# A change to a kernel

A Trainium2 kernel in Tile. Each change is traced through the code before it is run; then its result is given, and at the end why.

## The reference

~~~python
import numpy as np
def setup_inputs():
    return {
        "x": np.random.randn(8192, 8192).astype(np.float32),
        "shift": 100,
    }
def reference(x: np.ndarray, shift: int) -> np.ndarray:
    return np.roll(x, shift, axis=1)
import numpy as _np_drawn
_drawn = setup_inputs
def setup_inputs():
    _np_drawn.random.seed(242627970)
    return _drawn()
~~~

## The kernel

This version passes the check below.

~~~python
from contextlib import ExitStack
import concourse.bass as bass
import concourse.tile as tile
from concourse import bass_utils, mybir
from concourse._compat import with_exitstack
@with_exitstack
def kernel_body(
    ctx: ExitStack,
    tc: tile.TileContext,
    x: bass.AP,
    shift: int,
    out: bass.AP,
):
    nc = tc.nc
    n_rows, n_cols = x.shape
    s = shift % n_cols
    a = -(-s // 128) * 128
    g = a - s
    P = nc.NUM_PARTITIONS
    rings = [nc.sync, nc.scalar]
    Q = 4
    G = P * Q
    n_groups = n_rows // G
    if a == 0 or a > 512:
        for i in range(n_groups):
            r = slice(i * G, (i + 1) * G)
            rings[i % 2].dma_start(out=out[r, s:], in_=x[r, :n_cols - s])
            if s > 0:
                nc.gpsimd.dma_start(out=out[r, :s], in_=x[r, n_cols - s:])
        return
    n_staged = 4
    n_copied = n_groups - n_staged
    xt = x.rearrange("(k p q) c -> k p q c", q=Q, p=P)
    ot = out.rearrange("(k p q) c -> k p q c", q=Q, p=P)
    xm = x.rearrange("(c e j) w -> c j e w", e=16, j=4)
    om = out.rearrange("(c e j) w -> c j e w", e=16, j=4)
    def copy(c, j, lo, hi):
        return lambda ring: ring.dma_start(out=om[c, j, :, lo:hi], in_=xm[c, j, :, lo - s:hi - s])
    blocks = n_copied * G // 64
    mid = (a + n_cols) // 256 * 128
    copies = []
    for c in range(blocks):
        parts = ((a, mid), (mid, n_cols)) if c >= blocks - 2 else ((a, n_cols),)
        for j in range(4):
            copies += [(copy(c, j, lo, hi), hi - lo) for lo, hi in parts]
    stage = ctx.enter_context(tc.tile_pool(name="stage", bufs=1)).tile([P, Q, n_cols], x.dtype)
    W = 2048
    def load(k, q, lo):
        hi = min(lo + W, n_cols - s)
        return lambda ring: ring.dma_start(out=stage[:, q, lo + s:hi + s], in_=xt[k, :, q, lo:hi])
    def wrap(k):
        return lambda ring: ring.dma_start(out=stage[:, :, :s], in_=xt[k, :, :, n_cols - s:])
    def store(k, q, lo):
        return lambda ring: ring.dma_start(out=ot[k, :, q, lo:lo + W], in_=stage[:, q, lo:lo + W])
    phases = []
    for k in range(n_copied, n_groups):
        spots = [(q, lo) for q in range(Q) for lo in range(0, n_cols, W)]
        phases.append([wrap(k)] + [load(k, *at) for at in spots])
        phases.append([store(k, *at) for at in spots])
    total = sum(w for _, w in copies)
    issued, done, todo = 0, 0, list(copies)
    for n, side in enumerate(phases):
        begin, end = total * n / len(phases), total * (n + 1) / len(phases)
        for i, move in enumerate(side):
            move(rings[issued % 2])
            issued += 1
            upto = begin + (end - begin) * (i + 1) / len(side)
            while todo and done < upto:
                one, w = todo.pop(0)
                one(rings[issued % 2])
                issued += 1
                done += w
    reads = ctx.enter_context(tc.tile_pool(name="reads", bufs=n_copied))
    heads = ctx.enter_context(tc.tile_pool(name="heads", bufs=n_copied))
    tiles = []
    for k in range(n_copied):
        t = reads.tile([P, Q - 1, a], x.dtype)
        h = heads.tile([P, Q, a], x.dtype)
        lead = bass.AP(tensor=x.tensor, offset=(k * G + 1) * n_cols - s,
                       ap=[[Q * n_cols, P], [n_cols, Q - 1], [1, a]])
        nc.gpsimd.dma_start(out=t[:], in_=lead, single_packet=True)
        nc.gpsimd.dma_start(out=h[:, Q - 1, :s], in_=xt[k, :, Q - 1, n_cols - s:], single_packet=True)
        nc.vector.tensor_copy(h[:, :Q - 1, :s], t[:, :, :s])
        if g > 0:
            nc.gpsimd.dma_start(out=h[:, 0, s:], in_=xt[k, :, 0, :g], single_packet=True)
            nc.vector.tensor_copy(h[:, 1:, s:], t[:, :, s:])
        tiles.append(h)
    for k, h in enumerate(tiles):
        nc.gpsimd.dma_start(out=ot[k, :, :, :a], in_=h[:], single_packet=True)
_INS = ['x', 'shift']
_OUTS = [((8192, 8192), 'float32')]
_NUMBERS = {'shift': 100}
def kernel(**inputs):
    import numpy as _np
    import concourse.bacc as _bacc
    import concourse.tile as _tile
    from concourse import mybir as _mybir
    from concourse.bass_utils import run_bass_kernel_spmd as _run
    nc = _bacc.Bacc("TRN2", target_bir_lowering=False, num_devices=1)
    arrays, args = {}, []
    for name in _INS:
        if name in _NUMBERS:
            args.append(_NUMBERS[name])
            continue
        a = _np.ascontiguousarray(inputs[name])
        if a.dtype.kind in "iu":
            a = a.astype(_np.int64)
        arrays[f"in_{name}_dram"] = a
        args.append(nc.dram_tensor(f"in_{name}_dram", a.shape, _mybir.dt.from_np(a.dtype), kind="ExternalInput").ap())
    for i, (shape, dtype) in enumerate(_OUTS):
        dt = _mybir.dt.from_np(_np.dtype(dtype))
        args.append(nc.dram_tensor(f"out_{i}_dram", shape, dt, kind="ExternalOutput").ap())
    with _tile.TileContext(nc) as tc:
        kernel_body(tc, *args)
    r = _run(nc, [arrays], core_ids=[0])
    got = tuple(r.results[0][f"out_{i}_dram"] for i in range(len(_OUTS)))
    return got[0]
~~~

## The check

Each version is built for the chip and then run in the instruction-level simulator with its race detector on. The run must end, and the outputs must be finite and agree with the reference within bounds. A version can fail by a data race, a semaphore race, a deadlock, NaN or inf, wrong values, a read of memory that it has not written, or a refusal by the build. The simulator fills memory that was never written with NaN and refuses most reads of bytes that still belong to an earlier tile. Tile gives a tile its slot at its first write; tiles of one tag take their slots in the order in which the code first writes them, while other ready work may be reordered; a deadlock over slots is found when the kernel is built. The race detector takes semaphore waits and drains, with what follows from them, as order. Queue order serves between TensorE's matmuls and transposes, except in the row-tile case below; on another engine it does not order a compute instruction's write after an earlier compute instruction's read, whatever the distance. It also counts as data races, when nothing orders them, two engines on one PSUM bank and 32-partition quadrant, reads included; two matmuls from different row tiles of one tiling mode into one bank and quadrant; and two Pool instructions in which different Q7 cores both read or both write the same 16 partitions, the cores being counted from each operand's start partition. A wait on an engine's compute instruction covers its earlier compute instructions. Most reads of SBUF or PSUM bytes last written under another tensor's name are refused, padding included.

## Change 1, to the kernel above

~~~diff
--- before.py
+++ after.py
@@ -18,62 +18,26 @@
     g = a - s
     P = nc.NUM_PARTITIONS
     rings = [nc.sync, nc.scalar]
-    Q = 4
-    G = P * Q
-    n_groups = n_rows // G
     if a == 0 or a > 512:
-        for i in range(n_groups):
-            r = slice(i * G, (i + 1) * G)
+        for i in range(16):
+            r = slice(i * n_rows // 16, (i + 1) * n_rows // 16)
             rings[i % 2].dma_start(out=out[r, s:], in_=x[r, :n_cols - s])
             if s > 0:
                 nc.gpsimd.dma_start(out=out[r, :s], in_=x[r, n_cols - s:])
         return
-    n_staged = 4
-    n_copied = n_groups - n_staged
+    Q = 4
+    G = P * Q
+    n_st = n_rows // G
     xt = x.rearrange("(k p q) c -> k p q c", q=Q, p=P)
     ot = out.rearrange("(k p q) c -> k p q c", q=Q, p=P)
-    xm = x.rearrange("(c e j) w -> c j e w", e=16, j=4)
-    om = out.rearrange("(c e j) w -> c j e w", e=16, j=4)
-    def copy(c, j, lo, hi):
-        return lambda ring: ring.dma_start(out=om[c, j, :, lo:hi], in_=xm[c, j, :, lo - s:hi - s])
-    blocks = n_copied * G // 64
-    mid = (a + n_cols) // 256 * 128
-    copies = []
-    for c in range(blocks):
-        parts = ((a, mid), (mid, n_cols)) if c >= blocks - 2 else ((a, n_cols),)
-        for j in range(4):
-            copies += [(copy(c, j, lo, hi), hi - lo) for lo, hi in parts]
-    stage = ctx.enter_context(tc.tile_pool(name="stage", bufs=1)).tile([P, Q, n_cols], x.dtype)
-    W = 2048
-    def load(k, q, lo):
-        hi = min(lo + W, n_cols - s)
-        return lambda ring: ring.dma_start(out=stage[:, q, lo + s:hi + s], in_=xt[k, :, q, lo:hi])
-    def wrap(k):
-        return lambda ring: ring.dma_start(out=stage[:, :, :s], in_=xt[k, :, :, n_cols - s:])
-    def store(k, q, lo):
-        return lambda ring: ring.dma_start(out=ot[k, :, q, lo:lo + W], in_=stage[:, q, lo:lo + W])
-    phases = []
-    for k in range(n_copied, n_groups):
-        spots = [(q, lo) for q in range(Q) for lo in range(0, n_cols, W)]
-        phases.append([wrap(k)] + [load(k, *at) for at in spots])
-        phases.append([store(k, *at) for at in spots])
-    total = sum(w for _, w in copies)
-    issued, done, todo = 0, 0, list(copies)
-    for n, side in enumerate(phases):
-        begin, end = total * n / len(phases), total * (n + 1) / len(phases)
-        for i, move in enumerate(side):
-            move(rings[issued % 2])
-            issued += 1
-            upto = begin + (end - begin) * (i + 1) / len(side)
-            while todo and done < upto:
-                one, w = todo.pop(0)
-                one(rings[issued % 2])
-                issued += 1
-                done += w
-    reads = ctx.enter_context(tc.tile_pool(name="reads", bufs=n_copied))
-    heads = ctx.enter_context(tc.tile_pool(name="heads", bufs=n_copied))
-    tiles = []
-    for k in range(n_copied):
+    def piece(ring, row, lo, n):
+        o = row * n_cols + lo
+        dst = bass.AP(tensor=out.tensor, offset=o, ap=[[4 * n_cols, 16], [1, n]])
+        src = bass.AP(tensor=x.tensor, offset=o - s, ap=[[4 * n_cols, 16], [1, n]])
+        ring.dma_start(out=dst, in_=src)
+    reads = ctx.enter_context(tc.tile_pool(name="reads", bufs=n_st))
+    heads = ctx.enter_context(tc.tile_pool(name="heads", bufs=n_st))
+    def read_heads(k):
         t = reads.tile([P, Q - 1, a], x.dtype)
         h = heads.tile([P, Q, a], x.dtype)
         lead = bass.AP(tensor=x.tensor, offset=(k * G + 1) * n_cols - s,
@@ -84,9 +48,23 @@
         if g > 0:
             nc.gpsimd.dma_start(out=h[:, 0, s:], in_=xt[k, :, 0, :g], single_packet=True)
             nc.vector.tensor_copy(h[:, 1:, s:], t[:, :, s:])
-        tiles.append(h)
-    for k, h in enumerate(tiles):
-        nc.gpsimd.dma_start(out=ot[k, :, :, :a], in_=h[:], single_packet=True)
+        return h
+    per = G // 64
+    whole = n_st - 1
+    mid = (a + n_cols) // 256 * 128
+    tiles = [read_heads(k) for k in range(n_st)]
+    for c in range(n_rows // 64):
+        if c < whole * per:
+            for i, ring in enumerate(rings):
+                piece(ring, c * 64 + 2 * i, a, 2 * n_cols - a)
+        else:
+            parts = ((a, mid), (mid, n_cols)) if c >= n_rows // 64 - 4 and a < mid else ((a, n_cols),)
+            for j in range(4):
+                for lo, hi in parts:
+                    piece(rings[j % 2], c * 64 + j, lo, hi - lo)
+    nc.gpsimd.dma_start(out=ot[whole, :, :, :a], in_=tiles[whole][:], single_packet=True)
+    for k in range(whole):
+        nc.gpsimd.dma_start(out=ot[k, :, :, :a], in_=tiles[k][:], single_packet=True)
 _INS = ['x', 'shift']
 _OUTS = [((8192, 8192), 'float32')]
 _NUMBERS = {'shift': 100}
~~~

### Trace

1. The diff, in order.
   - Fallback branch: row slices become `i * n_rows // 16`; `Q`, `G` and the group count (`n_st`) move below it.
   - The `stage` pool, `load`/`wrap`/`store`, `copies` and the phase loop go.
   - New `piece(ring, row, lo, n)`: DRAM to DRAM with hand-built access patterns on `out.tensor` and `x.tensor`.
   - `reads` and `heads` get `bufs=n_st`; the loop body becomes `read_heads(k)`, returning `h`.
   - New loop over `n_rows // 64` blocks issuing pieces on sync and scalar.
   - Head stores: group `whole` first, then 0 to `whole - 1`.

2. Constants. s = 100, a = 128, g = 28, G = 512, n_st = 16, per = 8, whole = 15, mid = 8320 // 256 * 128 = 4096. Since a is neither 0 nor above 512, the fallback is not run.

3. Space. One `t` is 3 * 128 * 4 = 1536 B per partition and one `h` is 2048 B. Sixteen of each are 24 KiB and 32 KiB. The 128 KiB `stage` tile has gone, so 56 KiB fits easily.

4. Slots. Is any tile allocated a seventeenth time under its tag? `read_heads` runs for k = 0..15, so `t` and `h` each take 16 slots of 16. No slot is reused, so no release is waited for and no slot cycle can form.

5. Head contents. `t[p, q, :]` starts at row k*512+1+4p+q, column -100.
   - Its first 100 elements are the last 100 of row 4p+q, which the copy puts in `h[:, :3, :s]`.
   - Its next 28 are columns 0..27 of row 4p+q+1, put in `h[:, 1:, s:]`.
   - `h[:, 3, :s]` and `h[:, 0, s:]` come by DMA.

   All four rows by 128 columns are therefore written before the store reads them, and these are tracked SBUF tiles. For k = 15, p = 127, q = 2 the run begins at row 8191 less 100 and ends at column 27 of row 8191, in bounds. The vector copies are fp32 and both operands start at partition 0.

6. Pieces for c < 120. `piece(ring, c * 64 + 2 * i, a, 2 * n_cols - a)` has n = 16256. For c = 0, i = 0: dst offset 128, sixteen runs stepping 32768, each 16256 long. The run from row 0 column 128 ends at flat element 16383, the end of row 1. With i = 1 the rows are 2 and 3, then 6 and 7, and so on. Residues 0..3 mod 4 are all covered, up to row 63. At c = 60 the base is row 3840 with the same pattern; at c = 119 the last run covers rows 7678 and 7679. Two pieces never overlap. The smallest source offset is 28, so nothing underruns `x`.

7. Values of those pieces. The source is dst minus 100 in flat elements. Row 0 columns 128.. get x[0, 28..], right; row 1 columns 100.. get x[1, 0..], right. What of row 1 columns 0..99? They get x[0, 8092..8191], which is the wrong row: the reference wants x[1, 8092..]. So every odd row below 7680 first receives a wrong head, and correctness needs the head store of that group to land afterwards.

8. Does it land afterwards? The code writes `nc.gpsimd.dma_start(out=ot[k, :, :, :a], in_=tiles[k][:], single_packet=True)` for k = 0..14 after the whole piece loop. It covers columns 0..127 of all 512 rows, including every wrong head. The queues differ (sync or scalar against gpsimd), and the Trainium skill's DMA page says nothing orders DMAs across engines, so only a completion semaphore can. Tile generates the semaphores from write-after-write dependencies traced per instruction in program order. Both accesses name the same tensor: `out.tensor` in `piece`, and `out.rearrange` in `ot`. For k = 0 the pattern [[32768,128],[8192,4],[1,128]] meets the run [128, 16384) at 8192..8319, a real overlap of address sets. The tracked dependency makes the store wait for the 16 pieces of its group, eight blocks by two rings. Whether DRAM accesses enter that history is not shown in the printed lines; Tile's all-semaphores contract is what this rests on.

9. Could hand-built patterns hide the overlap? The patterns are plain step/count lists with offsets on the tensor itself, in the same flat coordinates as the rearranged view. A coarser range comparison would report more overlap and only add waits. Pieces before stores is also the program order, so the dependency points the right way.

10. Last group, c = 120..127. Pieces run over j = 0..3 with columns 128..8191; for c >= 124 they split at 4096 into [128, 4096) and [4096, 8192). Rows c*64+j+4e cover all 64 of each block. None touches columns below 128, so group 15's head store is disjoint from every piece and may go first. Pieces below row 7680 end exactly where group 15 begins. Head groups are mutually disjoint.

11. Circular waits? Reads depend only on `x`; pieces depend on nothing earlier that is written; the stores wait on pieces, reads and copies. The gpsimd queue carries all reads first, then group 15's store, then the waiting ones. No piece waits on a store, so the graph is acyclic.

12. DMA shape. The slowest dim is 16 on both sides, so sixteen engines each get one run of 16256 * 4 = 65024 B, under 64 KiB. That is far from the 65,535-descriptor limit, even if a run is cut. Patterns are contiguous in the last dim and fp32 on both sides, so sync and scalar need no cast. Gpsimd stores have the shape used before, four more of them; the 512 runs of 512 B per store are unchanged.

13. Semaphore order. No hand-written semaphores exist; all are Tile's, and the removed `stage` waits protected only the removed buffer.

14. Forecast. The riskiest access is the deliberate overwrite of odd-row heads from step 7. It closes by the later `ot[k, :, :, :a]` store on the same tensor, which Tile orders after the pieces. If that ordering were missing, a data race would be met first. Indices, bounds, slots and shapes all close, so a pass is expected.

Verdict before the run: it passes the check (chance of passing: 85 in 100).

### Result

The version passed the check. It also gave the right result on a Trainium2 chip.

## Why change 1 passed

A near version produced NaN or inf:

~~~text
output 0 (8192, 8192): relative error nan (under 2e-2 is asked for); farthest at (0, 0): nan for 0.5902423858642578; 131072 of 67108864 elements are not finite
~~~

From that version to this one:

~~~diff
--- before.py
+++ after.py
@@ -19,42 +19,23 @@
     P = nc.NUM_PARTITIONS
     rings = [nc.sync, nc.scalar]
-    Q = 4
-    G = P * Q
-    n_groups = n_rows // G
     if a == 0 or a > 512:
-        for i in range(n_groups):
-            r = slice(i * G, (i + 1) * G)
+        for i in range(16):
+            r = slice(i * n_rows // 16, (i + 1) * n_rows // 16)
             rings[i % 2].dma_start(out=out[r, s:], in_=x[r, :n_cols - s])
             if s > 0:
                 nc.gpsimd.dma_start(out=out[r, :s], in_=x[r, n_cols - s:])
         return
-    n_staged = 1
-    n_copied = n_groups - n_staged
+    Q = 4
+    G = P * Q
+    n_st = n_rows // G
     xt = x.rearrange("(k p q) c -> k p q c", q=Q, p=P)
     ot = out.rearrange("(k p q) c -> k p q c", q=Q, p=P)
-    xm = x.rearrange("(c e j) w -> c j e w", e=16, j=4)
-    om = out.rearrange("(c e j) w -> c j e w", e=16, j=4)
-    def copy(c, j, lo, hi):
-        return lambda ring: ring.dma_start(out=om[c, j, :, lo:hi], in_=xm[c, j, :, lo - s:hi - s])
-    blocks = n_copied * G // 64
-    mid = (a + n_cols) // 256 * 128
-    copies = []
-    for c in range(blocks):
-        parts = ((a, mid), (mid, n_cols)) if c >= blocks - 4 else ((a, n_cols),)
-        for j in range(4):
-            copies += [(copy(c, j, lo, hi), hi - lo) for lo, hi in parts]
-    W = 512
-    stage = ctx.enter_context(tc.tile_pool(name="stage", bufs=1)).tile([P, Q, g + n_cols], x.dtype)
-    def load(k, q, lo):
-        hi = min(lo + W, n_cols - s)
-        nc.gpsimd.dma_start(out=stage[:, q, a + lo:a + hi], in_=xt[k, :, q, lo:hi], single_packet=True)
-    def wrap(k):
-        nc.gpsimd.dma_start(out=stage[:, :, g:a], in_=xt[k, :, :, n_cols - s:], single_packet=True)
-    def store(k, q, lo):
-        nc.gpsimd.dma_start(out=ot[k, :, q, lo:lo + W], in_=stage[:, q, g + lo:g + lo + W], single_packet=True)
-    for i, (one, _) in enumerate(copies):
-        one(rings[i % 2])
-    reads = ctx.enter_context(tc.tile_pool(name="reads", bufs=n_copied))
-    heads = ctx.enter_context(tc.tile_pool(name="heads", bufs=n_copied))
+    def piece(ring, row, lo, n):
+        o = row * n_cols + lo
+        dst = bass.AP(tensor=out.tensor, offset=o, ap=[[4 * n_cols, 16], [1, n]])
+        src = bass.AP(tensor=x.tensor, offset=o - s, ap=[[4 * n_cols, 16], [1, n]])
+        ring.dma_start(out=dst, in_=src)
+    reads = ctx.enter_context(tc.tile_pool(name="reads", bufs=n_st))
+    heads = ctx.enter_context(tc.tile_pool(name="heads", bufs=n_st))
     def read_heads(k):
         t = reads.tile([P, Q - 1, a], x.dtype)
@@ -69,19 +50,20 @@
             nc.vector.tensor_copy(h[:, 1:, s:], t[:, :, s:])
         return h
-    spots = [(q, lo) for q in range(Q) for lo in range(0, n_cols, W)]
-    per = -(-len(spots) * n_staged // n_copied)
-    tiles = []
-    for k in range(n_copied, n_groups):
-        wrap(k)
-        for i, at in enumerate(spots):
-            if i % per == 0 and len(tiles) < n_copied:
-                tiles.append(read_heads(len(tiles)))
-            load(k, *at)
-    for k in range(n_copied, n_groups):
-        for i, at in enumerate(spots):
-            if i % per == 0 and tiles:
-                m = n_copied - len(tiles)
-                nc.gpsimd.dma_start(out=ot[m, :, :, :a], in_=tiles.pop(0)[:], single_packet=True)
-            store(k, *at)
+    per = G // 64
+    whole = n_st - 1
+    mid = (a + n_cols) // 256 * 128
+    tiles = [read_heads(k) for k in range(n_st)]
+    for c in range(n_rows // 64):
+        if c < whole * per:
+            for i, ring in enumerate(rings):
+                piece(ring, c * 64 + 2 * i, a, 2 * n_cols - a)
+        else:
+            parts = ((a, mid), (mid, n_cols)) if c >= n_rows // 64 - 4 and a < mid else ((a, n_cols),)
+            for j in range(4):
+                for lo, hi in parts:
+                    piece(rings[j % 2], c * 64 + j, lo, hi - lo)
+    nc.gpsimd.dma_start(out=ot[whole, :, :, :a], in_=tiles[whole][:], single_packet=True)
+    for k in range(whole):
+        nc.gpsimd.dma_start(out=ot[k, :, :, :a], in_=tiles[k][:], single_packet=True)
 _INS = ['x', 'shift']
 _OUTS = [((8192, 8192), 'float32')]
~~~

The pass holds because every group's head is read once and stored under its own index: `tiles = [read_heads(k) for k in range(n_st)]` makes 16, `ot[whole, :, :, :a]` stores the last and `for k in range(whole)` stores 0 to 14. The easiest break is a missing or early head store, since `piece(ring, c * 64 + 2 * i, a, 2 * n_cols - a)` puts wrong values in columns 0 to 99 of odd rows, and even rows get nothing there. The store comes later on the same tensor, and the Tile notes say that write-after-write order is tracked.

The near version lost two stores. With `n_staged = 1`, `n_copied` is 15; `spots` holds 64 and `per` is 5, so `i % per == 0` is true 13 times (0, 5, ..., 60). Only 13 heads were read, and only 13 stored, at `m = n_copied - len(tiles)`, which runs 2 to 14. Groups 0 and 1 kept unwritten columns below 128: 2 x 512 x 128 = 131072, the message's count, with (0, 0) among them. By the same arithmetic, groups 2 to 14 received heads of groups 0 to 12, which are finite but wrong. The rule comes from the code and the message: unwritten output reads as NaN.

The trace in hindsight. The forecast was right. Steps 7 and 8 decided it: the two-row pieces spoil odd-row heads, and the later `ot[k, :, :, :a]` store on `out` repairs them. Recounted: 16256 elements are 65024 B, the first run ends at flat element 16383, group 0 meets 16 pieces, the pools take 24 KiB and 32 KiB, and stores rise from 12 to 16. Step 8 left open whether DRAM writes through hand-built patterns enter Tile's history. The pass with the race detector on, and the right result on the chip, fit such a wait. The trace covered the near version's fault by counting 16 heads in step 4 and their stores in steps 8 and 10.

To carry over. When work is interleaved by a rounded-up stride, count how often the condition fires and compare it with the items to be issued, then check each item's store index. When bulk writes deliberately spill into a region, check that every spilled part is overwritten later through the same tensor.
